# A change to a kernel

A Trainium2 kernel in Tile for eight cores. Each change is traced through the code before it is run; then its result is given, and at the end why.

## The inputs

From the reference program:

~~~python
D_MODEL = 1024
BATCH = 1
SEQ = 256
DEPTH = 2
GRID_W = 64
CTX_LEN = 256
MIX_WIDTH = 2 * D_MODEL
SSD_WIDTH = D_MODEL
SSD_HEAD_DIM = 64
SSD_HEADS = SSD_WIDTH // SSD_HEAD_DIM
SSD_GROUPS = 2
SSD_HPG = SSD_HEADS // SSD_GROUPS
SSD_STATE = 128
SSD_CHUNK = 128
CONV_K = 3
CONV_CH = SSD_WIDTH + 2 * SSD_GROUPS * SSD_STATE
GLA_HEADS = 4
GLA_V_WIDTH = MIX_WIDTH - SSD_WIDTH
GLA_K_WIDTH = GLA_V_WIDTH // 2
GLA_DK = GLA_K_WIDTH // GLA_HEADS
GLA_DV = GLA_V_WIDTH // GLA_HEADS
GLA_GATE_RANK = 16
GLA_GATE_NORM = 16.0
GLA_CHUNK = 64
D_FF = 4 * D_MODEL
EPS = 1e-6
IN_COLS = (2 * SSD_WIDTH + 2 * SSD_GROUPS * SSD_STATE + 2 * SSD_HEADS
           + 2 * GLA_K_WIDTH + 2 * GLA_V_WIDTH + 2 * GLA_GATE_RANK)
kernel_name = 'hybrid_ssd_gla_prefix_dit_block'
_drawn_inputs = setup_float32
def setup_float32(seed: int = 0) -> dict:
    key = jax.random.key(0)
    ks = jax.random.split(key, 24)
    D = D_MODEL
    f32 = jnp.float32
    def nrm(k, shape, scale):
        return jax.random.normal(k, shape, f32) * scale
    dt0 = jnp.exp(jax.random.uniform(ks[10], (DEPTH, 2, SSD_HEADS), f32)
                  * (math.log(0.1) - math.log(0.001)) + math.log(0.001))
    return {
        'x': nrm(ks[0], (BATCH, SEQ, D), 1.0),
        'c': nrm(ks[1], (BATCH, D), 1.0),
        'ctx': nrm(ks[2], (BATCH, CTX_LEN, D), 1.0),
        'c_ctx': nrm(ks[3], (D,), 1.0),
        'w_ada': nrm(ks[4], (DEPTH, D, 6 * D), 0.5 * D ** -0.5),
        'b_ada': nrm(ks[5], (DEPTH, 6 * D), 0.02),
        'norm1_g': 1.0 + nrm(ks[6], (DEPTH, D), 0.02),
        'w_in': nrm(ks[7], (DEPTH, D, IN_COLS), D ** -0.5),
        'conv_w': nrm(ks[8], (DEPTH, CONV_K, CONV_K, CONV_CH), 1.0 / CONV_K),
        'conv_b': nrm(ks[9], (DEPTH, CONV_CH), 0.02),
        'dt_bias': dt0 + jnp.log(-jnp.expm1(-dt0)),
        'a_log': jnp.log(jax.random.uniform(ks[11], (DEPTH, 2, SSD_HEADS), f32, minval=1.0, maxval=16.0)),
        'd_skip': 1.0 + nrm(ks[12], (DEPTH, 2, SSD_HEADS), 0.02),
        'ssd_norm_g': 1.0 + nrm(ks[13], (DEPTH, SSD_WIDTH), 0.02),
        'gla_w2': nrm(ks[14], (DEPTH, 2, GLA_GATE_RANK, GLA_K_WIDTH), GLA_GATE_RANK ** -0.5),
        'gla_b2': nrm(ks[15], (DEPTH, 2, GLA_K_WIDTH), 0.02),
        'gla_norm_g': 1.0 + nrm(ks[16], (DEPTH, GLA_DV), 0.02),
        'w_out': nrm(ks[17], (DEPTH, MIX_WIDTH, D), MIX_WIDTH ** -0.5),
        'norm2_g': 1.0 + nrm(ks[18], (DEPTH, D), 0.02),
        'w_ff1': nrm(ks[19], (DEPTH, D, D_FF), D ** -0.5),
        'w_ff2': nrm(ks[20], (DEPTH, D_FF, D), D_FF ** -0.5),
        'final_norm_g': 1.0 + nrm(ks[21], (D,), 0.02),
    }
def setup_float32(seed=0):
    import zlib
    import numpy as np
    out = dict(_drawn_inputs(seed))
    spreads = {}
    factors = {'norm1_g': 4.978,
     'conv_b': 26.261,
     'd_skip': 200.0,
     'ssd_norm_g': 52.018,
     'gla_b2': 8.0,
     'gla_norm_g': 26.95,
     'norm2_g': 12.348,
     'final_norm_g': 20.732}
    for name, (base, spread) in spreads.items():
        noise = np.random.default_rng([zlib.crc32(name.encode()), seed]).standard_normal(out[name].shape)
        drawn = base * np.exp(spread * noise) if base else spread * noise
        out[name] = __import__('jax').numpy.asarray(drawn.astype(out[name].dtype))
    for name, factor in factors.items():
        out[name] = (out[name] * factor).astype(out[name].dtype)
    return out
def setup_inputs():
    return {k: jnp.asarray(v).astype(jnp.bfloat16) for k, v in setup_float32(0).items()}
~~~

## The kernel

This version passes the check below. Parts that the changes do not touch are left out, as marked.

~~~python
import numpy as np
import ml_dtypes
from concourse import mybir
import concourse.bass as bass
BF = mybir.dt.bfloat16
F32 = mybir.dt.float32
U8 = mybir.dt.uint8
AF = mybir.ActivationFunctionType
OP = mybir.AluOpType
AX = mybir.AxisListType
G8 = [list(range(8))]
EPS = 1e-6
PACE = 1
CORES = ("core_a", "core_b", "hbm")
def input_shard_spec():
    return {
        "x": (None, CORES, None),
        "ctx": (None, CORES, None),
        "c": (None, CORES),
        "c_ctx": (CORES,),
        "w_ada": (None, CORES, None),
        "dt_bias": (None, None, CORES),
# ... lines 23 to 34 left out
    ident = np.eye(128, dtype=np.float32)
# ... lines 36 to 44 left out
    sq = [(kc == mc) & (kj <= mi), (kc == mc) & (kj >= mi), kc == mc, (kc == 0) & (mc >= 0), (kc == 1) & (mc >= 0)]
# ... lines 46 to 53 left out
class Eng:
    def __init__(self, eng, key, strict, pin):
        self.eng, self.key, self.strict, self.pin, self.last = eng, key, strict, pin, None
    def __getattr__(self, name):
        f = getattr(self.eng, name)
        def call(*a, **k):
            i = f(*a, **k)
            if self.key in self.strict and self.last is not None:
                self.pin(i, self.last, "written order")
            self.last = i
            return i
        return call
def bc(ap, axis, n):
    a = ap.unsqueeze(axis)
    s = list(a.shape)
    s[axis] = n
    return a.broadcast_to(s)
def kernel(tc, ins, outs):
    nc = tc.nc
    P_ = nc.gpsimd
    out = outs[0]
    NOSYNC = mybir.DependencyInfo(mybir.DependencyClass.NoSync, mybir.DependencyReason.DATA)
    def after(a, b, why):
        tc.add_manual_dep(a.ins, b.ins.name, NOSYNC, reason=why)
    strict = set()
    V, S_, T_ = Eng(nc.vector, "V", strict, after), Eng(nc.scalar, "S", strict, after), Eng(nc.tensor, "T", strict, after)
    Y_ = Eng(nc.sync, "Y", strict, after)
    last_mm = {}
    def mm(t, o, lhsT, rhs, start, stop):
        i = T_.matmul(o, lhsT, rhs, start=start, stop=stop, skip_group_check=True)
        if id(t) in last_mm:
            after(i, last_mm[id(t)][0], "bank order")
        last_mm[id(t)] = (i, t)
        return i
# ... lines 88 to 91 left out
    with tc.sbuf_pool(name="per", bufs=1) as per, tc.sbuf_pool(name="wk", bufs=2) as wk, \
            tc.psum_pool(name="ps", bufs=1) as pp:
        def PT(shape, dt, name):
            return per.tile(shape, dt, name=name, tag=name)
        cur = {"s": 0}
        OWN = ("raw", "xbc", "qd", "em", "ug", "pay", "rec", "Hb", "Sb")
        def WT(shape, dt, name):
            nb = int(np.prod(shape[1:])) * (4 if dt == F32 else 2)
            if name.startswith(OWN):
                return wk.tile(shape, dt, name=name, tag=name, bufs=1)
            if nb <= 512:
                return wk.tile(shape, dt, name=name, tag=name, bufs=2)
            tag, b = ("k1", 6) if nb <= 1024 else ("k2", 4) if nb <= 2048 else ("k4", 2)
            tag += str(cur["s"])
            return wk.tile(shape, dt, name=name, tag=tag, bufs=b)
        def PS(name, dt=F32, small=False, shape=(128, 512)):
            tag, b = ("ps0", 4) if small or cur["s"] == 0 else ("ps1", 4)
            return pp.tile(list(shape), dt, name=name, tag=tag, bufs=b)
        pid = nc.sync.partition_id()
        SYNC = mybir.DependencyInfo(mybir.DependencyClass.Sync, mybir.DependencyReason.DATA)
        pace = {"on": False, "prev": []}
        def paced(i):
            if pace["on"]:
                if len(pace["prev"]) >= PACE:
                    hold(i, pace["prev"][-PACE])
                pace["prev"].append(i)
            return i
        def hold(i, prev):
            tc.add_manual_dep(i.ins, prev.ins.name, SYNC, reason="paced load")
# ... lines 121 to 141 left out
        ident = cA[:, 0:128]
# ... lines 143 to 150 left out
        def load_ada(l, part):
            lo, hi, tg = (0, 2048, "wadaA") if part == 0 else (2048, 6144, "wadaB")
            wada[l, part] = PT([128, hi - lo], BF, tg)
            for c0 in range(lo, hi, 2048):
                i = paced(Y_.dma_start(out=wada[l, part][:, c0 - lo:c0 - lo + 2048], in_=ins["w_ada"][l, :, c0:c0 + 2048]))
                lastload.append(i)
# ... lines 157 to 168 left out
        def small_loads():
            Y_.dma_start(out=cB[:], in_=d_cb[:, :])
            for h in range(2):
                Y_.dma_start(out=pb[64 * h:64 * h + 64, :, :],
                                  in_=ins["d_skip"][:, :, h].unsqueeze(0).broadcast_to([64, 2, 2]),
                                  allow_slow_non_contiguous=True)
            Y_.dma_start(out=cM[:], in_=d_mg[:, :])
        pb = PT([128, 2, 2], BF, "pb")
        w2p = PT([32, 2, 2, 128], BF, "w2p")
        V.memset(w2p[:], 0.0)
        SEC = {"z": 0, "xs": 1024, "B": 2048, "C": 2304, "q": 2592, "k": 3104, "v": 3616, "r": 4640}
        IDX = {n: i for i, n in enumerate(("xs", "B", "C", "z", "r", "k", "q", "v"))}
        win, wdt, wga = [], [], []
        def win_alloc(l):
            win.append([PT([128, 8, 128], BF, f"win{n}") for n in IDX])
            wdt.append(PT([128, 8, 2, 2], BF, "wdt"))
            wga.append(PT([128, 8, 32], BF, "wga"))
        def load_win(l, names, held=None):
            src = ins["w_in"][l, :, :].rearrange("(k p) n -> p k n", p=128)
            for n in names:
                if n == "dt":
                    for d in range(2):
                        j = paced(Y_.dma_start(out=wdt[l][:, :, d, :], in_=src[:, :, bass.ds(pid * 2 + 2560 + 16 * d, 2)],
                                              allow_slow_non_contiguous=True))
                        if held:
                            hold(j, held)
                    continue
                if n == "ga":
                    j = paced(Y_.dma_start(out=wga[l][:], in_=src[:, :, 5664:5696]))
                else:
                    if n in ("B", "C"):
                        off = (pid // 4) * 128 + SEC[n]
                    elif n in ("q", "k"):
                        off = (pid // 2) * 128 + SEC[n]
                    else:
                        off = pid * 128 + SEC[n]
                    j = paced(Y_.dma_start(out=win[l][IDX[n]][:], in_=src[:, :, bass.ds(off, 128)]))
                if held:
                    hold(j, held)
        wout = []
        wf1, wf2 = [], []
        def load_wout(l, part=(0, 1), held=None):
            if len(wout) == l:
                wout.append([PT([128, 8, 1024], BF, f"wout{j}") for j in range(2)])
            for j in part:
                for q in range(4):
                    i = paced(Y_.dma_start(out=wout[l][j][:, 2 * q:2 * q + 2, :],
                                          in_=ins["w_out"][l, j * 1024 + q * 256:j * 1024 + (q + 1) * 256, :].rearrange("(k p) n -> p k n", p=128)))
                    if held:
                        hold(i, held)
        def load_rest(l, held=None):
            wf1.append(PT([128, 8, 512], BF, "wf1"))
            wf2.append(PT([128, 4, 1024], BF, "wf2"))
            for q in range(2):
                i = paced(Y_.dma_start(out=wf1[l][:, 4 * q:4 * q + 4, :],
                                      in_=ins["w_ff1"][l, q * 512:(q + 1) * 512, :].rearrange("(k p) n -> p k n", p=128)))
                if held:
                    hold(i, held)
            for q in range(2):
                i = paced(Y_.dma_start(out=wf2[l][:, 2 * q:2 * q + 2, :],
                                      in_=ins["w_ff2"][l, q * 256:(q + 1) * 256, :].rearrange("(k p) n -> p k n", p=128)))
                if held:
                    hold(i, held)
        Y_.dma_start(out=pbr[:, 0, :],
                     in_=ins["dt_bias"][:, :, :].rearrange("l d h -> (l d h)").unsqueeze(0).broadcast_to([128, 8]))
        for d in range(2):
            Y_.dma_start(out=w2p[16 * d:16 * d + 16, :, d, :], in_=ins["gla_w2"][:, d, :, :].rearrange("l r n -> r l n"))
        win_alloc(0)
        load_win(0, ("dt", "ga"))
        def allgather(dst, src, pat, stream, sizes=None):
            with tc.collective(replica_groups=G8, shared_outs=[dst[:]], sems=1, stream=stream) as cc:
                (rs,) = cc.sems
                inc = cc.remote_dma_broadcast_einops(dst[:], src[:], remote_sem=rs, repeat=pat, sizes=sizes)
                cc.wait_inc(rs, inc, acquire=[dst[:]])
        def alltoall(pairs, stream):
            with tc.collective(replica_groups=G8, shared_outs=[d for d, _ in pairs], sems=1, stream=stream) as cc:
                (rs,) = cc.sems
                inc = 0
                for d, sr in pairs:
                    inc += cc.remote_dma_broadcast_einops(d, sr, remote_sem=rs, rearrange="R p S f -> S p R f")
                cc.wait_inc(rs, inc, acquire=[d for d, _ in pairs])
        def transp(rows, n, name, dt=F32):
            ps = PS("psT", BF, shape=(128, 128))
            T_.transpose(ps[:, 0:n], rows[0:n, :], ident[0:n, 0:n])
            t = PT([128, n], dt, name)
            V.tensor_copy(out=t[:], in_=ps[:, 0:n])
            return t
        omean = []
        for i in range(4):
            if i in (0, 2, 3):
                o_ = PT([128, 128], BF, "om%d" % i)
                V.memset(o_[:], (1.0 / 1024, 0, 1.0 / 512, 1.0 / 256)[i])
                omean.append(o_[:])
            else:
                omean.append(None)
        epsd = PT([128, 1], F32, "epsd")
        V.memset(epsd[:], EPS)
        oned = PT([128, 1], F32, "oned")
        V.memset(oned[:], 1.0)
        lnq = PT([128, 1], F32, "lnq")
        V.memset(lnq[:], float(np.log(128.0 ** -0.5)))
        SETN = {"silu": "silu_and_others", "sp": "softplus", "le": "natural_log_exp_and_others"}
        KIND = {AF.Silu: "silu", AF.Softplus: "sp", AF.Exp: "le", AF.Ln: "le"}
        tab = {"kind": None, "load": None, "ops": []}
        def TA(out, in_, func, **kw):
            kind = KIND[func]
            if tab["kind"] != kind:
                ld = nc.scalar.preload_act_table_set(SETN[kind])
                for f in tab["ops"]:
                    after(ld, f, "act table phase")
                if tab["load"] is not None:
                    after(ld, tab["load"], "act table phase")
                tab.update(kind=kind, load=ld, ops=[])
            i = S_.activation(out=out, in_=in_, func=func, **kw)
            after(i, tab["load"], "act table phase")
            tab["ops"].append(i)
            return i
        wsrc = PT([128, 512], BF, "wsrc")
        V.memset(wsrc[:], 0.0)
        def warm(n):
            ps = PS("warm")
            for _ in range(n):
                T_.matmul(ps[:], wsrc[:, 0:128], wsrc[:], start=True, stop=True, skip_group_check=True)
        strict.add("T")
        warm(8)
        cs = PT([128, 2], BF, "cs")
        cmx = PT([128, 2], F32, "cmx")
        V.tensor_scalar(out=cmx[:], in0=csr[:], scalar1=-80.0, scalar2=None, op0=OP.max)
        cex = PT([128, 2], F32, "cex")
        TA(out=cex[:], in_=cmx[:], func=AF.Exp, scale=-1.0)
        cln = PT([128, 2], F32, "cln")
        TA(out=cln[:], in_=cex[:], func=AF.Ln, bias=oned[:])
        csg = PT([128, 2], F32, "csg")
        TA(out=csg[:], in_=cln[:], func=AF.Exp, scale=-1.0)
        V.tensor_tensor(out=cs[:], in0=csr[:], in1=csg[:], op=OP.mult)
        def ada_mm(ps, off, l, part, behind=None):
            n = 16 if part == 0 else 32
            for t in range(n):
                i = mm(ps, ps[:, off + 2 * t:off + 2 * t + 2], wada[l, part][:, t * 128:(t + 1) * 128], cs[:], True, True)
                if behind is not None and t == 0:
                    after(i, behind, "fill")
        psa0 = PS("psada", small=True)
        def ada_first():
            ada_mm(psa0, 0, 0, 0)
        xsq = WT([64, 1024], BF, "xsq")
        xss = PT([64, 1], F32, "xss")
        V.scalar_tensor_tensor(out=xsq[:], in0=xt[:], scalar=1.0, in1=xt[:], op0=OP.mult, op1=OP.mult, accum_out=xss[:])
        xln = PT([64, 1], F32, "xln")
        TA(out=xln[:], in_=xss[:], func=AF.Ln, scale=1.0 / 1024, bias=epsd[0:64, :])
        xrs = PT([64, 1], F32, "xrs")
        TA(out=xrs[:], in_=xln[:], func=AF.Exp, scale=-0.5)
        anegf = PT([128, 8], F32, "anegf")
        TA(out=anegf[:], in_=pbr[:, 1, :], func=AF.Exp)
# ... lines 322 to 324 left out
        V.tensor_scalar(out=xh[:], in0=xt[:], scalar1=xrs[:], scalar2=None, op0=OP.mult)
        ada_first()
        psh = PS("psh", BF, shape=(128, 8, 64))
        for k in range(8):
            T_.transpose(psh[:, k, :], xh[:, k * 128:(k + 1) * 128], ident[0:64, 0:64])
        ugn, us = [], []
        for s in range(2):
# ... lines 332 to 334 left out
        def ug_gather(s):
            ug = WT([128, 8, 256], BF, "ug%d" % s)
            allgather(ug, us[s][0], "R p (k t) -> S p k (R t)", s, dict(k=8))
            ugn.append(ug)
# ... lines 339 to 343 left out
        hres = [PT([128, 8, 32], F32, f"h{s}") for s in range(2)]
        psx = PS("psx", BF, shape=(128, 8, 64))
        for k in range(8):
            T_.transpose(psx[:, k, :], xt[:, k * 128:(k + 1) * 128], ident[0:64, 0:64])
        mod = [PT([128, 6, 8, 2], F32, f"mod{l}") for l in range(2)]
        def ada_ex(ps, n, key, mid=None, behind=None):
            own = PT([128, n], F32, "adao" + key)
            V.tensor_copy(out=own[:], in_=ps[:, 0:n])
            g = PT([128, 8, n], F32, "adag" + key)
            if behind is not None:
                with tc.issue_after(behind.ins):
                    allgather(g, own, "R p f -> S p R f", "ada")
            else:
                allgather(g, own, "R p f -> S p R f", "ada")
            if mid:
                mid()
            sm = PT([128, n], F32, "adas" + key)
            def fin(l, part, off, behind=None):
                c0, c1 = (0, 2) if part == 0 else (2, 6)
                w = (c1 - c0) * 16
                i = V.tensor_reduce(out=sm[:, off:off + w], in_=g[:, :, off:off + w].rearrange("p r f -> p f r"), axis=AX.X, op=OP.add)
                if behind is not None:
                    after(i, behind, "fill")
                V.tensor_tensor(out=mod[l][:, c0:c1, :, :], in0=sm[:, off:off + w].rearrange("p (c k s) -> p c k s", c=c1 - c0, s=2),
                                in1=bc(p1[:, l * 48 + c0 * 8:l * 48 + c1 * 8].rearrange("p (c k) -> p c k", k=8), 3, 2), op=OP.add)
            return fin
        gsc = {}
        def mkG(l, which):
            base = 96 + 16 * which + 8 * l
            ch = 1 if which == 0 else 4
            t = PT([128, 8, 2], F32, f"G{l}{which}")
            t1 = PT([128, 8, 2], F32, f"Gt{l}{which}")
            V.tensor_scalar(out=t1[:], in0=mod[l][:, ch, :, :], scalar1=1.0, scalar2=None, op0=OP.add)
            V.tensor_tensor(out=t[:], in0=t1[:], in1=bc(p1[:, base:base + 8], 2, 2), op=OP.mult)
            gsc[l, which] = t
        p1 = transp(rows1, 128, "p1")
        ug_gather(0)
        ada_ex(psa0, 32, "a", lambda: ug_gather(1))(0, 0, 0)
        mkG(0, 0)
        for s in range(2):
            for k in range(8):
                sc, sh_ = gsc[0, 0][:, k, 1 - s:2 - s], mod[0][:, 0, k, 1 - s:2 - s]
                if k % 8 in (1, 4, 6):
                    S_.activation(out=ugn[s][:, k, :], in_=ugn[s][:, k, :], func=AF.Identity, scale=sc, bias=sh_)
                else:
                    iug = V.tensor_scalar(out=ugn[s][:, k, :], in0=ugn[s][:, k, :], scalar1=sc, scalar2=sh_, op0=OP.mult, op1=OP.add)
        p3 = transp(rows3, 54, "p3")
        p2 = transp(rows2, 38, "p2")
        for s in range(2):
            V.tensor_copy(out=hres[s][:], in_=psx[:, :, 32 * s:32 * s + 32])
        warm(10)
        strict.clear()
        diag, dskd = {}, {}
        def mk_diag(l, behind=None, behind_s=None):
            diag[l] = PT([128, 3, 9, 128], BF, "diag")
            for tap in (4, 3, 5, 0, 1, 2, 6, 7, 8):
                for t in range(3):
                    c0 = t * 18 + l * 9 + tap
                    if (l == 0 and tap in (3, 4, 5)) or (l == 1 and t == 1):
                        i = S_.activation(out=diag[l][:, t, tap, :], in_=ident, func=AF.Identity, scale=p3[:, c0:c0 + 1])
                        if behind_s is not None:
                            after(i, behind_s, "fill")
                    else:
                        i = V.tensor_scalar(out=diag[l][:, t, tap, :], in0=ident, scalar1=p3[:, c0:c0 + 1], scalar2=None, op0=OP.mult)
                        if behind is not None:
                            after(i, behind, "fill")
                yield
        def mk_dskd(l):
            dskd[l] = PT([128, 128], BF, "dskd%d" % l)
            V.tensor_scalar(out=dskd[l][:], in0=ident, scalar1=dsum[:, l:l + 1], scalar2=None, op0=OP.mult)
        for _ in mk_diag(0, iug, None):
            pass
        nb2 = PT([128, 4], F32, "nb2")
        V.tensor_scalar(out=nb2[:], in0=p2[:, 34:38], scalar1=-1.0, scalar2=None, op0=OP.mult)
        attms = [PT([128, 2, 2, 128], BF, f"attm{s}") for s in range(2)]
        for t in attms:
            P_.memset(t[:], 0.0)
        def rms_rs(h):
            sq = WT([128, 8, 32], BF, "nsq")
            S_.activation(out=sq[:], in_=h[:], func=AF.Square)
            ps = PS("psn")
            for k in range(8):
                mm(ps, ps[:, 0:32], omean[0], sq[:, k, :], k == 0, k == 7)
            ln = WT([128, 32], F32, "nln")
            TA(out=ln[:], in_=ps[:, 0:32], func=AF.Ln, bias=epsd[:])
            rs = WT([128, 32], F32, "nrs")
            TA(out=rs[:], in_=ln[:], func=AF.Exp, scale=-0.5)
            return rs
        def norm_mod(s, l, which, key, warmup=0):
            cur["s"] = s
            h, si = hres[s], 1 - s
            rs = rms_rs(h)
            warm(warmup)
            sh = mod[l][:, 0 if which == 0 else 3, :, si]
            hg = WT([128, 8, 32], F32, "nhg")
            V.tensor_tensor(out=hg[:], in0=h[:], in1=bc(gsc[l, which][:, :, si], 2, 32), op=OP.mult)
            h2 = WT([128, 8, 32], F32, "nh2")
            V.tensor_tensor(out=h2[:], in0=hg[:], in1=bc(rs[:], 1, 8), op=OP.mult)
            u = WT([128, 8 * 32], BF, "nu")
            V.tensor_tensor(out=u[:].rearrange("p (k t) -> p k t", k=8), in0=h2[:], in1=bc(sh, 2, 32), op=OP.add)
            ug = WT([128, 8, 256], BF, "ug%d" % s)
            allgather(ug, u, "R p (k t) -> S p k (R t)", s, dict(k=8))
            return ug
        def kview(ug, k):
            return ug[:, k, :]
        def steps(gen, n=100):
            s0 = cur["s"]
            for _ in range(n):
                if next(gen, "end") == "end":
                    break
            cur["s"] = s0
        TAPS = {0: [4, 3, 5], 1: [4, 0, 1, 2, 3, 5, 6, 7, 8]}
        def proj(l, ug, name, ps, off):
            o = ps[:, off:off + 256]
            for k in range(8):
                mm(ps, o, win[l][IDX[name]][:, k, :], kview(ug, k), k == 0, k == 7)
        def phaseA(l, s, ug, full, r):
            names = ("xs", "B", "C") if full else ("xs", "B")
            raw = WT([128, 3, 256], BF, "raw%d" % s)
            act = WT([128, 3, 256], BF, "xbc%d" % s)
            r["act"] = act
            for t, n in enumerate(names):
                cur["s"] = s
                ps = PS("psraw")
                proj(l, ug, n, ps, 0)
                r["first"] = S_.copy(out=raw[:, t, :], in_=ps[:, 0:256])
                yield
            for t, n in enumerate(names):
                cur["s"] = s
                ps = PS("pscv")
                taps = TAPS[s]
                nr = 1 if s == 0 else 4
                ncol = 256 // nr
                iv = raw[:, t, :].rearrange("p (r c) -> p r c", r=nr)
                ov = ps[:, 0:256].rearrange("p (r c) -> p r c", r=nr)
                for i, tap in enumerate(taps):
                    dr, dc = tap // 3 - 1, tap % 3 - 1
                    r0, r1 = max(0, -dr), nr - max(0, dr)
                    c0, c1 = max(0, -dc), ncol - max(0, dc)
                    mm(ps, ov[:, r0:r1, c0:c1], diag[l][:, t, tap, :],
                       iv[:, r0 + dr:r1 + dr, c0 + dc:c1 + dc], i == 0, i == len(taps) - 1)
                bcol = p2[:, 28 + 2 * t + l:29 + 2 * t + l]
                TA(out=act[:, t, :], in_=ps[:, 0:256], func=AF.Silu, bias=bcol)
                yield
            if full:
                cur["s"] = s
                zr = WT([128, 8, 3, 32], BF, "pay%d" % s)
                ps = PS("pszr")
                proj(l, ug, "z", ps, 0)
                proj(l, ug, "r", ps, 256)
                TA(out=zr[:, :, 0:3:2, :].rearrange("p r a t -> p a r t"),
                   in_=ps[:].rearrange("p (a r t) -> p a r t", a=2, r=8), func=AF.Silu)
                r["zr"] = zr
        lastG = {}
        def phaseG(l, s, ug, g):
            cur["s"] = s
            psd = PS("psdt")
            for m in range(2):
                for k in range(8):
                    mm(psd, psd[:, m * 4:m * 4 + 4], ug[:, k, m * 128:(m + 1) * 128],
                       wdt[l][:, k, :, :].rearrange("p d h -> p (d h)"), m == 0 and k == 0, m == 1 and k == 7)
            psg = PS("psga")
            og_ = psg[0:32, 0:256]
            for k in range(8):
                mm(psg, og_, wga[l][:, k, :], kview(ug, k), k == 0, k == 7)
            yield
            cur["s"] = s
            dtr = WT([128, 2, 2, 2], F32, "dtr")
            V.tensor_tensor(out=dtr[:], in0=psd[:, 0:8].rearrange("p (m d h) -> p d m h", m=2, d=2),
                            in1=bc(pbr[:, 0, 4 * l:4 * l + 4].rearrange("p (d h) -> p d h", d=2), 2, 2), op=OP.add)
            dt = WT([128, 2, 2, 2], F32, "dt")
            TA(out=dt[:], in_=dtr[:], func=AF.Softplus)
            mdt = WT([128, 2, 4, 64], BF, "mdt")
            P_.tensor_tensor(out=mdt[:], in0=bc(msk, 2, 4), in1=bc(dt[:].rearrange("p d m h -> p d (m h)"), 3, 64), op=OP.mult)
            gab = WT([32, 256], BF, "gab")
            S_.copy(out=gab[:], in_=psg[0:32, 0:256])
            psl = PS("psla")
            for d in range(2):
                mm(psl, psl[:, d * 256:(d + 1) * 256], w2p[:, l, d, :], gab[:], True, True)
            la = WT([128, 2, 256], F32, "la")
            for d in range(2):
                TA(out=la[:, d, :], in_=psl[:, d * 256:(d + 1) * 256], func=AF.Softplus, scale=-1.0,
                   bias=nb2[:, 2 * l + d:2 * l + d + 1])
            bcu = WT([128, 2, 256], F32, "bcu")
            V.tensor_tensor_scan(out=bcu[:, 0, :], data0=rm, data1=la[:, 0, :], initial=0.0, op0=OP.mult, op1=OP.add)
            V.tensor_tensor_scan(out=bcu[:, 1, ::-1], data0=rm, data1=la[:, 1, ::-1], initial=0.0, op0=OP.mult, op1=OP.add)
            g["G"] = dt, mdt, bcu
        CS = {0: [0, 1, 2, 3], 1: [3, 2, 1, 0]}
        class Mix:
            def __init__(b, l, s, ug, A, G, full, prev=None):
                b.l, b.s, b.ug, b.A, b.G, b.full, b.prev = l, s, ug, A, G, full, prev
                b.nst = 4 if s == 0 else 3
            def kq(b):
                cur["s"] = b.s
                psk = PS("pskq")
                proj(b.l, b.ug, "k", psk, 0)
                if b.full:
                    proj(b.l, b.ug, "q", psk, 256)
                n = 512 if b.full else 256
                b.kqt = WT([128, 512], BF, "kq")
                S_.copy(out=b.kqt[:, 0:n], in_=psk[:, 0:n])
            def v(b):
                cur["s"] = b.s
                psv = PS("psv")
                for m in range(2):
                    for k in range(8):
                        mm(psv, psv[:, m * 128:(m + 1) * 128], b.ug[:, k, m * 128:(m + 1) * 128],
                           win[b.l][IDX["v"]][:, k, :], k == 0, k == 7)
                b.vp = WT([128, 2, 128], BF, "vp")
                S_.copy(out=b.vp[:], in_=psv[:, 0:256].rearrange("p (m n) -> p m n", m=2))
# ... lines 554 to 591 left out
            def diff(b):
                cur["s"] = b.s
                psD = PS("psD")
                for x in range(2):
                    mm(psD, psD[:], sqf[:, 2, :], b.R[:, x, :, :].rearrange("p a i -> p (a i)"), x == 0, False)
                for x in range(2):
                    mm(psD, psD[:].rearrange("p (a i) -> p a i", a=8), nid[:], bc(b.chl[:, x, :], 2, 64), False, x == 1)
                b.D = WT([128, 8, 64], F32, "D")
                S_.activation(out=b.D[:].rearrange("p a i -> p (a i)"), in_=psD[:], func=AF.Relu, scale=-1.0)
# ... lines 601 to 665 left out
            def gatt(b):
                cur["s"] = b.s
                psat = PS("psat")
                for d in range(2):
                    for m in range(2):
                        sl = slice(m * 128, (m + 1) * 128)
                        mm(psat, psat[:, (d * 2 + m) * 128:(d * 2 + m + 1) * 128], b.ki[:, d, sl], b.qd[:, d, sl], True, True)
                b.attm = attms[b.s]
                V.copy_predicated(out=b.attm[:], mask=bc(mgl, 2, 2), data=psat[:].rearrange("p (d m i) -> p d m i", d=2, m=2))
            def tok(b):
                cur["s"] = b.s
                act = b.A["act"]
                psx = PS("psxb", BF)
                for t in range(2):
                    for m in range(2):
                        T_.transpose(psx[:, (2 * t + m) * 128:(2 * t + m + 1) * 128], act[:, t, m * 128:(m + 1) * 128], ident)
                b.xb = WT([128, 2, 2, 128], BF, "xb")
                S_.copy(out=b.xb[:].rearrange("p a m n -> p (a m n)"), in_=psx[:])
                b.xw = WT([128, 2, 4, 64], BF, "xw")
                V.tensor_tensor(out=b.xw[:].rearrange("p d a q -> p d (a q)"), in0=bc(b.xb[:, 0, :, :].rearrange("p m n -> p (m n)"), 1, 2),
                                in1=b.wb[:].rearrange("p d a q -> p d (a q)"), op=OP.mult)
# ... lines 687 to 699 left out
            def states(b):
                cur["s"] = b.s
                b.pss = [PS("psst%d" % c2) for c2 in range(2)]
                for c2 in range(2):
                    sl = slice(64 * c2, 64 * c2 + 64)
                    for d in range(2):
                        for m in range(2):
                            if 2 * m + c2 in CS[d][:b.nst]:
                                mm(b.pss[c2], b.pss[c2][:, (2 * d + m) * 128:(2 * d + m + 1) * 128], b.xb[sl, 1, m, :],
                                   b.xw[sl, d, 2 * m:2 * m + 2, :].rearrange("p h q -> p (h q)"), True, True)
            def rec(b):
# ... lines 711 to 714 left out
                for i in range(b.nst):
                    for d in range(2):
                        c = CS[d][i]
                        H = Hc[d]
# ... lines 719 to 735 left out
            def yo(b):
                cur["s"] = b.s
                CT = b.A["act"][:, 2, :]
# ... lines 739 to 749 left out
            def y0(b):
# ... lines 751 to 756 left out
                for c2 in range(2):
                    sl = slice(64 * c2, 64 * c2 + 64)
                    for h in range(2):
                        hs = slice(64 * h, 64 * h + 64)
                        for m in range(2):
                            for d in range(2):
                                mm(b.psy[c2], b.psy[c2][hs, m * 64:(m + 1) * 64], b.xb[sl, 0, m, hs], b.M[sl, d, 2 * m + h, :], False, False)
            def y1(b):
                cur["s"] = b.s
                for c2 in range(2):
                    sl = slice(64 * c2, 64 * c2 + 64)
                    for m in range(2):
                        for d in range(2):
                            if b.entry[d][2 * m + c2] is not zst:
                                mm(b.psy[c2], b.psy[c2][:, m * 64:(m + 1) * 64], b.tt[sl, d, m, :], ident[sl, sl], False, False)
                pay = b.A["zr"]
                for c2 in range(2):
                    zv = pay[:, :, 0, :].rearrange("p (m c e) t -> p m c e t", m=2, c=2)[:, :, c2, :, :]
                    V.tensor_tensor(out=zv, in0=b.psy[c2][:, 0:128].rearrange("p (m e t) -> p m e t", m=2, e=2), in1=zv, op=OP.mult)
            def o(b):
                cur["s"] = b.s
                pay = b.A["zr"]
                pso = PS("pso")
                first = True
                for d in range(2):
                    for m in range(2):
                        mm(pso, pso[:, m * 128:(m + 1) * 128], b.vp[:, m, :], b.attm[:, d, m, :], first, False)
                        first = False
                inter = [(d, c) for d in range(2) for c in CS[d] if b.gentry[d].get(c) is not None]
                for n_, (d, c) in enumerate(inter):
                    mm(pso, pso[:, c * 64:(c + 1) * 64], b.gentry[d][c][:], b.qd[:, d, c * 64:(c + 1) * 64], False, n_ == len(inter) - 1)
                S_.copy(out=pay[:, :, 1, :], in_=pso[:, 0:256].rearrange("p (r t) -> p r t", r=8))
            def send(b):
                cur["s"] = b.s
                pay = b.A["zr"]
                b.got = WT([128, 8, 3, 32], BF, "rec%d" % b.s)
                alltoall([(b.got[:].rearrange("p r a t -> p r (a t)"), pay[:].rearrange("p r a t -> p r (a t)"))], b.s)
        def outproj(l, s, rec):
            cur["s"] = s
            si = 1 - s
            ysq = WT([128, 8, 2, 32], BF, "osq")
            S_.activation(out=ysq[:], in_=rec[:, :, 0:2, :], func=AF.Square)
            pst = PS("psos")
            pv = pst[:, 0:192].rearrange("p (g t) -> p g t", g=6)
            for r in range(8):
                mm(pst, pv[:, r // 4, :], omean[2], ysq[:, r, 0, :], r == 0, False)
            for r in range(8):
                mm(pst, pv[:, 2 + r // 2, :], omean[3], ysq[:, r, 1, :], False, r == 7)
            lns = WT([128, 6, 32], F32, "olns")
            TA(out=lns[:], in_=pv, func=AF.Ln, bias=epsd[:])
            rs = WT([128, 6, 32], F32, "ors")
            TA(out=rs[:], in_=lns[:], func=AF.Exp, scale=-0.5)
            yield
            hg = WT([128, 2, 8, 32], BF, "ohg")
            V.tensor_tensor(out=hg[:, 0, :, :], in0=rec[:, :, 0, :], in1=bc(p2[:, 8 + 8 * l:16 + 8 * l], 2, 32), op=OP.mult)
            og = WT([128, 8, 32], BF, "oog")
            V.tensor_tensor(out=og[:], in0=rec[:, :, 1, :], in1=rec[:, :, 2, :], op=OP.mult)
            for h in range(2):
                V.tensor_scalar(out=hg[:, 1, h::2, :], in0=og[:, h::2, :], scalar1=p2[:, 24 + 2 * l + h:25 + 2 * l + h],
                                scalar2=None, op0=OP.mult)
            yield
            hn = WT([128, 2, 8, 32], BF, "ohn")
            V.tensor_tensor(out=hn[:, 0, :, :].rearrange("p (g s) t -> p g s t", g=2),
                            in0=hg[:, 0, :, :].rearrange("p (g s) t -> p g s t", g=2), in1=bc(rs[:, 0:2, :], 2, 4), op=OP.mult)
            V.tensor_tensor(out=hn[:, 1, :, :].rearrange("p (g s) t -> p g s t", g=4),
                            in0=hg[:, 1, :, :].rearrange("p (g s) t -> p g s t", g=4), in1=bc(rs[:, 2:6, :], 2, 2), op=OP.mult)
            ps = PS("psop")
            for ct in range(8):
                yield
                cur["s"] = s
                for j in range(2):
                    for r in range(8):
                        mm(ps, ps[:, ct * 32:(ct + 1) * 32], wout[l][j][:, r, ct * 128:(ct + 1) * 128], hn[:, j, r, :],
                           j == 0 and r == 0, j == 1 and r == 7)
            yield
            resid(l, s, ps, 2)
        def resid(l, s, ps, ch):
            si = 1 - s
            tmp = WT([128, 8, 32], F32, "rtmp")
            V.tensor_tensor(out=tmp[:], in0=ps[:, 0:256].rearrange("p (k t) -> p k t", k=8), in1=bc(mod[l][:, ch, :, si], 2, 32), op=OP.mult)
            V.tensor_tensor(out=hres[s][:], in0=hres[s][:], in1=tmp[:], op=OP.add)
        def ffn(l, s, u2, hook=lambda p, i: None, warmup=0):
            cur["s"] = s
            hid = WT([128, 4, 256], BF, "hid")
            for ct in range(4):
                ps = PS("psf1")
                o = ps[:, 0:256]
                for k in range(8):
                    mm(ps, o, wf1[l][:, k, ct * 128:(ct + 1) * 128], kview(u2, k), k == 0, k == 7)
                rl = WT([128, 256], BF, "rl")
                S_.activation(out=rl[:], in_=ps[:, 0:256], func=AF.Relu)
                ih = V.tensor_tensor(out=hid[:, ct, :], in0=rl[:], in1=ps[:, 0:256], op=OP.mult)
                hook(ct, ih)
                cur["s"] = s
            snd = WT([128, 8, 256], BF, "fsnd")
            sv = snd[:].rearrange("p r (c t) -> p c r t", c=8)
            for c2 in range(4):
                ps = PS("psf2")
                for ci in range(2):
                    ct = 2 * c2 + ci
                    for k in range(4):
                        mm(ps, ps[:, ci * 256:(ci + 1) * 256], wf2[l][:, k, ct * 128:(ct + 1) * 128], hid[:, k, :], k == 0, k == 3)
                o, i_ = sv[:, 2 * c2:2 * c2 + 2, :, :], ps[:].rearrange("p (c r t) -> p c r t", c=2, r=8)
                i = S_.copy(out=o, in_=i_) if c2 % 2 == 0 else V.tensor_copy(out=o, in_=i_)
                hook(4 + c2, i)
                cur["s"] = s
            rcv = WT([128, 8, 256], BF, "frcv")
            alltoall([(rcv[:], snd[:])], s)
            warm(warmup)
            def fin():
                cur["s"] = s
                ps = PS("psrs")
                for r in range(8):
                    mm(ps, ps[:, 0:256], ident, rcv[:, r, :], r == 0, r == 7)
                resid(l, s, ps, 5)
            return fin
        ug = ugn
        nid = PT([128, 128], BF, "nid")
        i = V.tensor_scalar(out=nid[:], in0=ident, scalar1=-1.0, scalar2=None, op0=OP.mult)
        after(i, iug, "startup order")
        zst = PT([128, 128], BF, "zst")
        V.memset(zst[:], 0.0)
        dsum = PT([128, 2], F32, "dsum")
        ids = V.tensor_tensor(out=dsum[:], in0=pb[:, :, 0], in1=pb[:, :, 1], op=OP.add)
        after(ids, iug, "startup order")
        for l in range(2):
            mk_dskd(l)
        A0, G0 = [{}, {}], [{}, {}]
        gG = [phaseG(0, s, ug[s], G0[s]) for s in range(2)]
        gA = [phaseA(0, s, ug[s], True, A0[s]) for s in range(2)]
        b0 = Mix(0, 0, ug[0], A0[0], G0[0], True)
        b1 = Mix(0, 1, ug[1], A0[1], G0[1], True, b0)
        strict.update("TY")
        load_wout(0)
        load_rest(0)
        steps(gG[0], 1)
        steps(gG[1], 1)
        b0.kq()
        steps(gG[0])
        steps(gG[1])
        b0.v()
        b0.cols()
        b1.cols()
        b1.kq()
        b0.diff()
        b1.diff()
        b1.v()
        b0.exps()
# ... lines 905 to 916 left out
        b0.rec()
        psa = PS("psada", small=True)
        ada_mm(psa, 0, 0, 1)
        ada0 = ada_ex(psa, 64, "b", behind=b0.pool)
# ... lines 921 to 926 left out
        b0.send()
        pace["on"] = True
        load_ada(1, 0)
        load_ada(1, 1)
# ... lines 931 to 951 left out
        keep = {}
        keep["u2c"] = norm_mod(0, 0, 1, "f")
        psa = PS("psada", small=True)
        ada_mm(psa, 0, 1, 0)
        ada_mm(psa, 32, 1, 1)
        ada1 = ada_ex(psa, 96, "c", behind=b1.pool)
        steps(outproj(0, 1, b1.got))
        def hookc(p, i):
            if p == 1:
                keep["u2l"] = norm_mod(1, 0, 1, "f")
            if p == 5:
                ada1(1, 0, 0)
                mkG(1, 0)
        f0 = ffn(0, 0, keep["u2c"], hookc)
        dg = mk_diag(1)
        def hookl(p, i):
            if p == 0:
                load_wout(1, (0,), i)
            steps(dg, 1)
            if p == 3:
                f0()
            if p == 4:
                keep["ugc"] = norm_mod(0, 1, 0, "u")
            if p == 7:
                ada1(1, 1, 32)
                mkG(1, 1)
        f1 = ffn(0, 1, keep["u2l"], hookl)
        steps(dg)
        ugc = keep["ugc"]
        strict.difference_update("VS")
        Ac, Al, Gc, Gl = {}, {}, {}, {}
        aC, gC = phaseA(1, 0, ugc, False, Ac), phaseG(1, 0, ugc, Gc)
        bC = Mix(1, 0, ugc, Ac, Gc, False)
        steps(gC, 1)
        bC.kq()
# ... lines 987 to 989 left out
        f1()
        ugl = norm_mod(1, 1, 0, "u")
        bC.exps()
        steps(aC, 2)
        bC.gstates()
        bC.grec()
        steps(aC)
        bC.tok()
        bC.states()
        bC.rec()
        aL, gL = phaseA(1, 1, ugl, True, Al), phaseG(1, 1, ugl, Gl)
        bL = Mix(1, 1, ugl, Al, Gl, True, bC)
        steps(gL, 1)
        bL.kq()
        steps(gL)
        bL.cols()
        steps(aL, 2)
        load_wout(1, (1,), Al["first"])
        load_rest(1, Al["first"])
        bL.diff()
        bL.exps()
        bL.v()
        steps(aL, 1)
        bL.gstates()
        bL.grec()
        bL.gatt()
        steps(aL, 3)
        bL.tok()
        bL.cb()
        bL.states()
        bL.rec()
        steps(aL)
        bL.y0()
        bL.yo()
        bL.y1()
        bL.o()
        bL.send()
        warm(5)
        steps(outproj(1, 1, bL.got))
        ffn(1, 1, norm_mod(1, 1, 1, "f", 8), warmup=6)()
        hg = WT([128, 8, 32], BF, "nhg")
        V.tensor_tensor(out=hg[:], in0=hres[1][:], in1=bc(p2[:, 0:8], 2, 32), op=OP.mult)
        sq = WT([128, 8, 4, 32], BF, "fsq")
        S_.activation(out=sq[:], in_=bc(hres[1][:], 2, 4), func=AF.Square)
        pst = PS("psft")
        for k in range(8):
            mm(pst, pst[:, 0:1], sq[:, k, :, :].rearrange("p q t -> p (q t)"), omean[0][:, 0:1], k == 0, k == 7)
        pso = PS("psfo", BF)
        for k in range(8):
            q = k // 2
            T_.transpose(pso[32 * q:32 * q + 32, (k % 2) * 128:(k % 2) * 128 + 128], hg[:, k, :], ident, tile_position=(0, 32 * q))
        lnf = WT([128, 1], F32, "lnf")
        TA(out=lnf[:], in_=pst[:, 0:1], func=AF.Ln, bias=epsd[:])
        rsf = WT([128, 1], F32, "rsf")
        TA(out=rsf[:], in_=lnf[:], func=AF.Exp, scale=-0.5)
        fo = PT([128, 256], BF, "fo")
        V.tensor_scalar(out=fo[:], in0=pso[:, 0:256], scalar1=rsf[:], scalar2=None, op0=OP.mult)
        fg = PT([128, 8, 256], BF, "fg")
        allgather(fg, fo, "R p f -> S p R f", 1)
        for q in range(4):
            (nc.sync, nc.scalar)[q % 2].dma_start(
                out=out[0, :, q * 256:(q + 1) * 256].rearrange("(r t) c -> t r c", t=32), in_=fg[32 * q:32 * q + 32, :, :])
~~~

## The check

Each version is built for the chip and then run in the instruction-level simulator with its race detector on. The run must end, and the outputs must be finite and agree with the reference within bounds. A version can fail by a data race, a semaphore race, a deadlock, NaN or inf, wrong values, a read of memory that it has not written, or a refusal by the build. The simulator fills memory that was never written with NaN and refuses most reads of bytes that still belong to an earlier tile. Tile gives a tile its slot at its first write; tiles of one tag take their slots in the order in which the code first writes them, while other ready work may be reordered; a deadlock over slots is found when the kernel is built.

## Change 1, to the kernel above

~~~diff
--- before.py
+++ after.py
@@ -247,6 +247,18 @@
                 for d, sr in pairs:
                     inc += cc.remote_dma_broadcast_einops(d, sr, remote_sem=rs, rearrange="R p S f -> S p R f")
                 cc.wait_inc(rs, inc, acquire=[d for d, _ in pairs])
+        def allgather2(dsts, srcs, pat, stream, sizes):
+            with tc.collective(replica_groups=G8, shared_outs=[d[:] for d in dsts], sems=2, stream=stream) as cc:
+                incs = [cc.remote_dma_broadcast_einops(d[:], sr, remote_sem=rs, repeat=pat, sizes=sizes)
+                        for d, sr, rs in zip(dsts, srcs, cc.sems)]
+                for d, rs, inc in zip(dsts, cc.sems, incs):
+                    cc.wait_inc(rs, inc, acquire=[d[:]])
+        def alltoall2(dsts, srcs, stream):
+            with tc.collective(replica_groups=G8, shared_outs=[d[:] for d in dsts], sems=2, stream=stream) as cc:
+                incs = [cc.remote_dma_broadcast_einops(d[:], sr[:], remote_sem=rs, rearrange="R p S f -> S p R f")
+                        for d, sr, rs in zip(dsts, srcs, cc.sems)]
+                for d, rs, inc in zip(dsts, cc.sems, incs):
+                    cc.wait_inc(rs, inc, acquire=[d[:]])
         def transp(rows, n, name, dt=F32):
             ps = PS("psT", BF, shape=(128, 128))
             T_.transpose(ps[:, 0:n], rows[0:n, :], ident[0:n, 0:n])
@@ -429,7 +441,7 @@
             rs = WT([128, 32], F32, "nrs")
             TA(out=rs[:], in_=ln[:], func=AF.Exp, scale=-0.5)
             return rs
-        def norm_mod(s, l, which, key, warmup=0):
+        def norm_mod(s, l, which, key, warmup=0, split=False):
             cur["s"] = s
             h, si = hres[s], 1 - s
             rs = rms_rs(h)
@@ -441,11 +453,15 @@
             V.tensor_tensor(out=h2[:], in0=hg[:], in1=bc(rs[:], 1, 8), op=OP.mult)
             u = WT([128, 8 * 32], BF, "nu")
             V.tensor_tensor(out=u[:].rearrange("p (k t) -> p k t", k=8), in0=h2[:], in1=bc(sh, 2, 32), op=OP.add)
+            if split:
+                ugs = [WT([128, 4, 256], BF, "ug%d%d" % (s, q)) for q in range(2)]
+                allgather2(ugs, [u[:, 128 * q:128 * q + 128] for q in range(2)], "R p (k t) -> S p k (R t)", s, dict(k=4))
+                return ugs
             ug = WT([128, 8, 256], BF, "ug%d" % s)
             allgather(ug, u, "R p (k t) -> S p k (R t)", s, dict(k=8))
             return ug
         def kview(ug, k):
-            return ug[:, k, :]
+            return ug[k // 4][:, k % 4, :] if isinstance(ug, list) else ug[:, k, :]
         def steps(gen, n=100):
             s0 = cur["s"]
             for _ in range(n):
@@ -837,38 +853,72 @@
             V.tensor_tensor(out=hres[s][:], in0=hres[s][:], in1=tmp[:], op=OP.add)
         def ffn(l, s, u2, hook=lambda p, i: None, warmup=0):
             cur["s"] = s
+            si = 1 - s
             hid = WT([128, 4, 256], BF, "hid")
+            split = isinstance(u2, list)
+            pf = {}
+            def ff1(ct, ks):
+                for k in ks:
+                    mm(pf[ct], pf[ct][:, 0:256], wf1[l][:, k, ct * 128:(ct + 1) * 128], kview(u2, k), k == 0, k == 7)
+            if split:
+                for ct in range(4):
+                    pf[ct] = PS("psf1")
+                    ff1(ct, range(4))
             for ct in range(4):
-                ps = PS("psf1")
-                o = ps[:, 0:256]
-                for k in range(8):
-                    mm(ps, o, wf1[l][:, k, ct * 128:(ct + 1) * 128], kview(u2, k), k == 0, k == 7)
+                if split:
+                    ff1(ct, range(4, 8))
+                else:
+                    pf[ct] = PS("psf1")
+                    ff1(ct, range(8))
                 rl = WT([128, 256], BF, "rl")
-                S_.activation(out=rl[:], in_=ps[:, 0:256], func=AF.Relu)
-                ih = V.tensor_tensor(out=hid[:, ct, :], in0=rl[:], in1=ps[:, 0:256], op=OP.mult)
+                S_.activation(out=rl[:], in_=pf[ct][:, 0:256], func=AF.Relu)
+                ih = V.tensor_tensor(out=hid[:, ct, :], in0=rl[:], in1=pf[ct][:, 0:256], op=OP.mult)
                 hook(ct, ih)
                 cur["s"] = s
-            snd = WT([128, 8, 256], BF, "fsnd")
-            sv = snd[:].rearrange("p r (c t) -> p c r t", c=8)
-            for c2 in range(4):
-                ps = PS("psf2")
+            nsp = 2 if split else 1
+            w = 256 // nsp
+            snds = [WT([128, 8, w], BF, "fsnd%d" % q) for q in range(nsp)]
+            svs = [t[:].rearrange("p r (c t) -> p c r t", t=32) for t in snds]
+            gate = mod[l][:, 5, :, si]
+            pq = {}
+            def ff2(c2, ks):
                 for ci in range(2):
                     ct = 2 * c2 + ci
-                    for k in range(4):
-                        mm(ps, ps[:, ci * 256:(ci + 1) * 256], wf2[l][:, k, ct * 128:(ct + 1) * 128], hid[:, k, :], k == 0, k == 3)
-                o, i_ = sv[:, 2 * c2:2 * c2 + 2, :, :], ps[:].rearrange("p (c r t) -> p c r t", c=2, r=8)
-                i = S_.copy(out=o, in_=i_) if c2 % 2 == 0 else V.tensor_copy(out=o, in_=i_)
+                    for k in ks:
+                        mm(pq[c2], pq[c2][:, ci * 256:(ci + 1) * 256], wf2[l][:, k, ct * 128:(ct + 1) * 128], hid[:, k, :], k == 0, k == 3)
+            for c2 in range(4):
+                if split and c2 == 0:
+                    for c in range(2):
+                        pq[c] = PS("psf2")
+                        ff2(c, range(3))
+                if split and c2 < 2:
+                    ff2(c2, (3,))
+                else:
+                    pq[c2] = PS("psf2")
+                    ff2(c2, range(4))
+                for ci in range(2):
+                    ct = 2 * c2 + ci
+                    o, i_ = svs[ct * nsp // 8][:, ct % (8 // nsp), :, :], pq[c2][:, ci * 256:(ci + 1) * 256].rearrange("p (r t) -> p r t", r=8)
+                    g_ = gate[:, ct:ct + 1]
+                    if (ci if c2 == 3 else c2) % 2 == 0:
+                        i = S_.activation(out=o, in_=i_, func=AF.Copy, scale=g_)
+                    else:
+                        i = V.tensor_scalar(out=o, in0=i_, scalar1=g_, scalar2=None, op0=OP.mult)
                 hook(4 + c2, i)
                 cur["s"] = s
-            rcv = WT([128, 8, 256], BF, "frcv")
-            alltoall([(rcv[:], snd[:])], s)
+            rcvs = [WT([128, 8, w], BF, "frcv%d" % q) for q in range(nsp)]
+            if split:
+                alltoall2(rcvs, snds, s)
+            else:
+                alltoall([(rcvs[0][:], snds[0][:])], s)
             warm(warmup)
             def fin():
                 cur["s"] = s
                 ps = PS("psrs")
-                for r in range(8):
-                    mm(ps, ps[:, 0:256], ident, rcv[:, r, :], r == 0, r == 7)
-                resid(l, s, ps, 5)
+                for q in range(nsp):
+                    for r in range(8):
+                        mm(ps, ps[:, w * q:w * q + w], ident, rcvs[q][:, r, :], r == 0, r == 7)
+                V.tensor_tensor(out=hres[s][:], in0=ps[:, 0:256].rearrange("p (k t) -> p k t", k=8), in1=hres[s][:], op=OP.add)
             return fin
         ug = ugn
         nid = PT([128, 128], BF, "nid")
@@ -1026,14 +1076,14 @@
         bL.send()
         warm(5)
         steps(outproj(1, 1, bL.got))
-        ffn(1, 1, norm_mod(1, 1, 1, "f", 8), warmup=6)()
+        ffn(1, 1, norm_mod(1, 1, 1, "f", 11, True), warmup=6)()
         hg = WT([128, 8, 32], BF, "nhg")
         V.tensor_tensor(out=hg[:], in0=hres[1][:], in1=bc(p2[:, 0:8], 2, 32), op=OP.mult)
-        sq = WT([128, 8, 4, 32], BF, "fsq")
-        S_.activation(out=sq[:], in_=bc(hres[1][:], 2, 4), func=AF.Square)
+        sq = WT([128, 8, 32], BF, "nsq")
+        S_.activation(out=sq[:], in_=hres[1][:], func=AF.Square)
         pst = PS("psft")
         for k in range(8):
-            mm(pst, pst[:, 0:1], sq[:, k, :, :].rearrange("p q t -> p (q t)"), omean[0][:, 0:1], k == 0, k == 7)
+            mm(pst, pst[:, 0:1], bc(sq[:, k, :], 1, 4), omean[0][:, 0:1], k == 0, k == 7)
         pso = PS("psfo", BF)
         for k in range(8):
             q = k // 2
~~~

### Trace

1. The diff, hunk by hunk.
- `allgather2`, `alltoall2`: collectives with `sems=2`, two broadcasts and one wait per destination.
- `norm_mod(..., split=False)`: with split, tiles `ug10`, `ug11` of [128,4,256] BF, 2048 bytes each.
- `kview`: picks `ug[k // 4][:, k % 4, :]` for a list.
- `ffn`, ff1: four `psf1` tiles opened together in the split case, k 0..3 first, k 4..7 later.
- `ffn`, ff2: for split, `pq[0]`, `pq[1]` take k 0..2 first and k 3 later. `fsnd`, `frcv` become lists. The gate `mod[l][:, 5, :, si]` is applied before sending.
- `fin`: sums each half and adds straight into `hres`.
- Tail: the last `ffn` uses split, and its `norm_mod` has warmup 11. `fsq` becomes `nsq`, [128,8,32], with a broadcast stationary operand.

2. Does `allgather2` match shapes and semaphores? The sources are `u[:, 0:128]` and `u[:, 128:256]`, with k=4 and t=32. Column k*32+t of `u` holds channel block k, so half 0 holds k 0..3 and half 1 holds k 4..7. Each destination is [128,4,256] with (R t) = 8*32 = 256. `kview(ug, 5)` gives `ug[1][:, 1, :]`, which is block 5. Each broadcast has its own `rs` from `zip(dsts, srcs, cc.sems)`, and each wait uses its own `inc` and acquires only its own tile, so one half's increments cannot meet the other half's wait. Both tiles are in `shared_outs`. Closed by the `zip`.

3. Slots of the new tiles. `ug10` and `ug11` start with "ug", so `OWN` gives each its own tag with one buffer: 4096 bytes more, written once in the kernel. In the split case `fsnd0`, `fsnd1`, `frcv0`, `frcv1` are 8*128*2 = 2048 bytes, so they join tag `k21` with 4 slots, alongside `hid`, also 4*256*2 = 2048. That is five tiles over four slots. The order of first writes is `hid`, `fsnd0`, `fsnd1`, `frcv0`, `frcv1`; the fifth needs the slot of `hid`. The last readers of `hid` are the ff2 matmuls, which precede the copies into `fsnd`, which precede the send. No cycle. In the non-split case the names `fsnd0` and `frcv0` are 4096 bytes and stay in `k4`.

4. PSUM slots of ff1. `cur["s"]` is 1, so `PS` uses `ps1` with 4 slots, one bank per tile. `pf[0]`..`pf[3]` fill all four. Can they be starved by an older tile? `psn` and `warm` of `norm_mod` come earlier on the strict T queue, and their readers do not depend on ff1. Then `pq[0]` needs the slot of `pf[0]`, whose last reader is `ih` for ct 0. `pq[1]` needs `pf[1]`, `pq[2]` needs `pf[2]`, and `pq[3]` needs `pf[3]`. Each is read by V and S after its k=7 matmul, and those matmuls stand before ff2 in T order. There is no circular wait.

5. Accumulation in ff1. `ff1(ct, range(4))` runs k=0 with start True on columns 0:256 of bank ct, then k 1..3. The other three banks are then started. A start clears written bits only in its own 2 KiB bank, per the Trainium skill on PSUM. Nothing else starts in bank ct before `ff1(ct, range(4, 8))`, so k 4..7 add onto k 0..3 and k=7 stops. Correct.

6. Does the same hold for ff2? Here one bank carries two column groups: `pq[c2][:, ci * 256:(ci + 1) * 256]`, ci 0 and 1. The split code runs `for c in range(2): pq[c] = PS("psf2"); ff2(c, range(3))`. Trip c=0 in T order:
 - ci=0 (ct=0): k=0 start True, bank bits cleared, columns 0:256 written and bits set; k=1 and k=2 add.
 - ci=1 (ct=1): k=0 start True. This clears the bits of the whole bank on the written quadrants, columns 0:256 included, leaving their data. Columns 256:512 are written; k=1 and k=2 add.

 The next call for this bank is `ff2(0, (3,))`:
 - ci=0: k=3, start False, stop True, on columns 0:256. Their bits are clear, so the matmul overwrites rather than adds.
 - ci=1: k=3 on columns 256:512. Their bits are set, so it adds.

 Columns 0:256 therefore end with only `wf2[l][:, 3, ...]` times `hid[:, 3, :]`; the contributions of k 0, 1, 2 are gone. This is exactly the Trainium skill's case of two groups open in one bank and quadrant, where the second `first_mm` makes the first group's next matmul overwrite its partial sum with no error.

7. Could anything restore the sum? The strict T order and `after(i, last_mm[id(t)][0], "bank order")` fix the sequence just traced, so no schedule moves k=3 of ci=0 ahead of the start of ci=1. `skip_group_check=True` is passed in `mm`, so no group check is asked for there. Trip c=1 repeats the fault for ct=2. Trips c2=2 and 3 use `ff2(c2, range(4))` with ci outermost and k innermost: ci=0 is complete before the start of ci=1, so they are right. The non-split calls take that branch too. Bits are the same on every core, so all eight send wrong partial sums for channel blocks 0 and 2.

8. Does the loss reach the output? `svs[ct * 2 // 8][:, ct % 4]` carries ct 0 and 2 in `fsnd0`, and `fin` adds the sum to `hres[1]` with no later correction. `norm2_g` is scaled by 12.348 and the activation is a squared relu, so the feed-forward term is large against the residual. Three quarters of each of two blocks out of eight is missing, about 256 of 1024 channels. The final RMS mean then shifts every channel as well. The values stay finite.

9. The gate move. The sum over cores of gate times partial equals gate times the sum, so `resid(..., 5)` may go. `mod[l][:, 5]` is written by the part 1 `fin` (c0=2, c1=6), the same write that supplies shift index 3 read by the preceding `norm_mod(..., which=1)`. `g_` is a [128,1] F32 column in SBUF and `i_` the sole PSUM tensor input, legal for both VectorE and ScalarE. For c2=3 the split between engines goes by ci, so S and V may both want one PSUM bank; Tile serializes same-bank pairs of two engines.

10. `fin` starts `ps[:, 0:128]`, runs r 0..7 to the end, then starts `ps[:, 128:256]`. The first group is complete before the second start, and a clear removes bits, not data. `rcvs[q][:, r, :]` has 128 columns. Correct.

11. Tail. `bc(sq[:, k, :], 1, 4)` is [128,4,32], 128 stationary columns with a step of 0 on the middle dim, the same values the four copies held. The partition is still dim 0. Output `pst[:, 0:1]` keeps 128 rows. `nsq` is 512 bytes with two buffers. The Trainium skill names no limit this breaks for a zero step in the stationary operand.

12. Weighing. Buffers, semaphores, slots and the ff1 split hold. The split ff2 loses k 0..2 for channel blocks 0 and 2 on every schedule, silently, and the result is finite. The comparison with the reference is expected to be the first thing to fail.

Verdict before the run: it gives wrong values (chance of passing: 4 in 100).

### Result

The version was refused by the build.

~~~text
AssertionError: matmul: the stationary operand (lhsT) lowers to [[256, 128], [0, 4], [1, 32]], which must be a [K, M] pattern with exactly one free dimension (got 3 dims including the partition dim); slice or rearrange lhsT so its free dims merge (the compiler back end: "RHS AP can only have one free dimension")
~~~

## Trying a fix

The message is about lhsT in the tail, `bc(sq[:, k, :], 1, 4)`. Its 256 is the row of `nsq` (8 * 32 elements) over 128 partitions; `[0, 4]` is the broadcast and `[1, 32]` the tokens. Steps 0 and 1 cannot merge into one free dimension. The change set this off by dropping `fsq`, whose four stored copies merge to 128 columns of step 1. The repair can supply stored copies, so those lines return; no other printed stationary operand is broadcast. The refusal also hid the fault of step 6: in `ff2`, `k == 0` starts both column groups of one bank, and the start for ci=1 clears the bits under ci=0 before its k=3. One start per bank, at ci=0, lets ci=1 overwrite on clear bits and keeps both open sums, while the split order stays.

~~~diff
--- before.py
+++ after.py
@@ -886,5 +886,6 @@
                     ct = 2 * c2 + ci
                     for k in ks:
-                        mm(pq[c2], pq[c2][:, ci * 256:(ci + 1) * 256], wf2[l][:, k, ct * 128:(ct + 1) * 128], hid[:, k, :], k == 0, k == 3)
+                        mm(pq[c2], pq[c2][:, ci * 256:(ci + 1) * 256], wf2[l][:, k, ct * 128:(ct + 1) * 128], hid[:, k, :],
+                           ci == 0 and k == 0, ci == 1 and k == 3)
             for c2 in range(4):
                 if split and c2 == 0:
@@ -1080,9 +1081,9 @@
         hg = WT([128, 8, 32], BF, "nhg")
         V.tensor_tensor(out=hg[:], in0=hres[1][:], in1=bc(p2[:, 0:8], 2, 32), op=OP.mult)
-        sq = WT([128, 8, 32], BF, "nsq")
-        S_.activation(out=sq[:], in_=hres[1][:], func=AF.Square)
+        sq = WT([128, 8, 4, 32], BF, "fsq")
+        S_.activation(out=sq[:], in_=bc(hres[1][:], 2, 4), func=AF.Square)
         pst = PS("psft")
         for k in range(8):
-            mm(pst, pst[:, 0:1], bc(sq[:, k, :], 1, 4), omean[0][:, 0:1], k == 0, k == 7)
+            mm(pst, pst[:, 0:1], sq[:, k, :, :].rearrange("p q t -> p (q t)"), omean[0][:, 0:1], k == 0, k == 7)
         pso = PS("psfo", BF)
         for k in range(8):
~~~

The stationary operand again has one free dimension of 128 columns. In `ff2` both groups of each bank now keep their sums in the split and unsplit orders. `fsq` is 2048 bytes and joins `k21` as a sixth tile after `frcv1`; it takes a slot whose send must end, and it is written after `fin`, so no cycle appears. The 4096 extra bytes of `ug10` and `ug11`, and the two-semaphore collectives, remain untested and are the main risk. Chance of passing: 86 in 100.

The patched version was refused by the build.

~~~text
ValueError: Not enough space for pool "wk" with 96.9375 kb per partition, max_allocated=0 in MemoryType.SB. There was 96.46875 kb per partition left
Pool allocated at kernel.py:92
~~~

### A second try, on top of the first

The first try's cause stands: the operand message is gone, and the space fault behind it now shows; the result does not yet test the `ff2` repair. Pool `wk` asks 96.9375 kb of 96.46875 kb, so 0.46875 kb (480 bytes) is missing. The change's `WT([128, 4, 256], BF, "ug%d%d" % (s, q))` makes `ug10` and `ug11`. Both names begin with "ug", an entry of `OWN`, so each gets its own tag, 4 * 256 * 2 = 2048 bytes with one buffer, 4 kb together, beside `ug0` and `ug1`. Without them `wk` needs 92.9375 kb. A repair can hold both halves in existing slots. A name outside `OWN` sends 2048-byte tiles to `k21`, which already has four; this keeps two separate tiles and two waits, unlike halves of one `ug1`.

~~~diff
--- before.py
+++ after.py
@@ -455,5 +455,5 @@
             V.tensor_tensor(out=u[:].rearrange("p (k t) -> p k t", k=8), in0=h2[:], in1=bc(sh, 2, 32), op=OP.add)
             if split:
-                ugs = [WT([128, 4, 256], BF, "ug%d%d" % (s, q)) for q in range(2)]
+                ugs = [WT([128, 4, 256], BF, "nug%d%d" % (s, q)) for q in range(2)]
                 allgather2(ugs, [u[:, 128 * q:128 * q + 128] for q in range(2)], "R p (k t) -> S p k (R t)", s, dict(k=4))
                 return ugs
~~~

`wk` falls by 4 kb to 92.9375 kb, which fits. In `k21` the order becomes `nug10`, `nug11`, `hid`, `fsnd0`, `fsnd1`, `frcv0`, `frcv1`, `fsq`. `fsnd1` and `frcv0` can take the slots of the two halves, whose last readers are ff1 matmuls before ff2; `frcv1` can take that of `hid`, and `fsq` that of `fsnd0`. No wait points forward. The two-semaphore collectives still have to pass the race detector. Chance of passing: 86 in 100.

The patched version passed the check.

The build and the check now accept the three repairs together: stored copies, one start per bank in `ff2`, and both halves in `k21`. No run tested the `ff2` flags alone, and the patched version was not run on a chip. The patch cures the faults. It gives up the smaller `nsq` tile and the halves' own buffers, which now share four slots with `hid`, `fsnd0`, `frcv0` and others.

## Why change 1 failed

Two rules decide the two refusals, and a third decides the values that a build of this version would give. For a plain matmul like these, the builder takes the stationary operand only if it lowers to a partition dimension and one free dimension, after the free dims that can merge have merged. That rule comes from the message. A broadcast axis has step 0, so it cannot merge with the tokens that follow; before the change the copies stood in memory in `fsq`, and the only broadcast there was an input of `S_.activation`, which the check accepted.

A pool's tags must fit together in the space left in SBUF. That rule comes from the second message. Every distinct name caught by `OWN` opens a tag that holds its bytes beside the shared ones. Before the change the gather of the last `norm_mod` reused `ug1`, and nothing further was reserved.

The third rule is the one of step 6: a start must not clear the written bits of a group that is still open in its bank and quadrant. Before the change each `ff2` group ended before the next one in its bank started.

On a chip. The build refuses this version, so no program exists and nothing reaches a chip.

The trace in hindsight. Step 11 went wrong. It reached the right line, described the operand as "128 stationary columns with a step of 0 on the middle dim", and closed it with "The Trainium skill names no limit this breaks", that is, on the absence of a rule. The printed code gave warning: every other stationary operand that it shows is a plain slice or a whole tile, and the old line spent a fourfold tile and a `rearrange` to merge `(q t)` before the matmul.

Step 3 counted the 4096 extra bytes rightly but set them against no total, so step 12 could not close with "Buffers, semaphores, slots and the ff1 split hold": the second run refused pool `wk`.

Steps 6 and 7 stand by the skill page on PSUM. No run showed their fault, because the build stopped first. The patched version no longer has it: its flags are `ci == 0 and k == 0, ci == 1 and k == 3`. Ranking it first, in step 12 and in the verdict, was the error, since a build refusal precedes any value.

To carry over. When a change feeds a broadcast or otherwise stepped view to a matmul as the stationary operand, write out its [step, count] pairs and check that all free dimensions merge into one; a zero step over a count above 1 does not merge with a following run. When it adds a tile under a tag of its own, add those bytes, times the tag's buffers, to the pool's total before calling the space safe.
